# A change to a kernel

A Trainium2 kernel in Tile. Each change is traced through the code before it is run; then its result is given, and at the end why.

## The inputs

From the reference program:

~~~python
D_MODEL = 2048
BATCH = 1
SEQ = 256
DEPTH = 1
CHUNK = 64
Q_BLOCK = 128
ROPE_THETA = 500000.0
EPS = 1e-6
NEG_INF = -1e30
N_BRANCHES = 2
MLA_HEADS = 8
MLA_NOPE = 128
MLA_ROPE = 64
MLA_V = 128
MLA_Q_RANK = 512
MLA_KV_RANK = 256
DSA_HEADS = 8
DSA_KV_HEADS = 2
DSA_GROUP = DSA_HEADS // DSA_KV_HEADS
DSA_HEAD_DIM = 128
DSA_ROT = DSA_HEAD_DIM // 4
IDX_HEADS = 16
IDX_DIM = 64
IDX_ROT = IDX_DIM // 4
DSA_TOPK_MAX = 256
PEER_HEADS = 8
PEER_N_KEYS = 128
PEER_N_EXPERTS = PEER_N_KEYS * PEER_N_KEYS
PEER_KEY_DIM = 128
PEER_TOPK = 16
PEER_TOKEN_BLOCK = 128
IN_SIZES = (
    MLA_Q_RANK,
    MLA_KV_RANK,
    MLA_ROPE,
    DSA_HEADS * DSA_HEAD_DIM,
    DSA_KV_HEADS * DSA_HEAD_DIM,
    DSA_KV_HEADS * DSA_HEAD_DIM,
    IDX_HEADS * IDX_DIM,
    IDX_DIM,
    IDX_HEADS,
    N_BRANCHES * D_MODEL,
)
IN_WIDTH = sum(IN_SIZES)
D_MIX = D_MODEL
MLSTM_WIDTH = D_MIX // 2
MLSTM_HEADS = 4
MLSTM_HEAD_DIM = MLSTM_WIDTH // MLSTM_HEADS
MLSTM_CHUNK = 128
CONV_WIDTH = 4
def setup_inputs(seed=0):
    out = dict(first_inputs(seed))
    for name, value in second_inputs(seed + 1).items():
        if name != "x":
            out[name + "_2"] = value
    return out
def setup_inputs(seed=0):
    import zlib
    import numpy as np
    out = dict(_drawn_inputs(seed))
    spreads = {}
    factors = {}
    for name, (base, spread) in spreads.items():
        noise = np.random.default_rng([zlib.crc32(name.encode()), seed]).standard_normal(out[name].shape)
        drawn = base * np.exp(spread * noise) if base else spread * noise
        out[name] = __import__('jax').numpy.asarray(drawn.astype(out[name].dtype))
    for name, factor in factors.items():
        out[name] = (out[name] * factor).astype(out[name].dtype)
    return out
~~~

## The kernel

This version passes the check below. Parts that the changes do not touch are left out, as marked.

~~~python
from contextlib import ExitStack
import numpy as np
import concourse.bass as bass
import concourse.tile as tile
from concourse import mybir
dt = mybir.dt
F32, F32R, F16, U32, I32 = dt.float32, dt.float32r, dt.float16, dt.uint32, dt.int32
AF = mybir.ActivationFunctionType
OP = mybir.AluOpType
AX = mybir.AxisListType
P = 128
T = 256
TB = 2
D = 2048
KD = D // P
EPS = 1e-6
LOW = -3.0e38
SOON = 800
class Halves:
    def __init__(self, tiles, h):
        self.tiles, self.h = tiles, h
    def __getitem__(self, at):
        i, a = divmod(at[1].start, self.h)
        return self.tiles[i][at[0], a:a + at[1].stop - at[1].start]
class Ctx:
    def __init__(self, ctx, tc):
        self.tc, self.nc = tc, tc.nc
        nc = self.nc
        pool = lambda name, bufs, **kw: ctx.enter_context(tc.tile_pool(name=name, bufs=bufs, **kw))
        self.const = pool("const", 1)
# ... lines 31 to 36 stand in the diff
        nc.gpsimd.memset(self.pad3.tile([P, 112], F32, name="pad"), 0.0)
        self.ps = pool("psum", 2, space=bass.MemoryType.PSUM)
        it = self.const.tile([P, P], F32, name="iota_f")
        nc.gpsimd.iota(it, pattern=[[1, P]], base=0, channel_multiplier=-1,
                       allow_small_or_imprecise_dtypes=True)
        self.diff = it
        self.ident = self.const.tile([P, P], F32, name="ident")
        nc.vector.tensor_scalar(self.ident, it, 0.0, None, op0=OP.is_equal)
        self.iota = self.const.tile([P, P], F16, name="iota_h")
        nc.gpsimd.iota(self.iota, pattern=[[1, P]], base=0, channel_multiplier=0,
                       allow_small_or_imprecise_dtypes=True)
        self.half_pi = self.const.tile([P, 1], F32, name="half_pi")
        nc.vector.memset(self.half_pi, float(np.pi / 2))
        self.x = self.state.tile([P, TB, D], F32, name="x")
        self.sq = self.small.tile([P, TB, 4], F32, name="x_sq")
        self.sq2 = self.small.tile([P, TB, 4], F32, name="x_sq2")
        self.twice, self.first, self.normed, self.done, self.fused = False, {}, {}, set(), {}
# ... lines 54 to 58 left out
        self.lo = [None, None]
# ... lines 60 to 66 left out
    def load_x(self, src, tb):
        for c in range(4):
            cc = slice(c * 512, (c + 1) * 512)
            self.nc.sync.dma_start(self.x[:, tb, cc], src[tb * P:(tb + 1) * P, cc])
            self.square(self.x[:, tb, cc], self.sq[:, tb, c:c + 1])
    def square(self, src, dst):
        junk = self.ps.tile([P, 512], F32, name="ps_u", bufs=2)
        self.nc.scalar.activation(junk, src, AF.Square, accum_out=dst)
    def add_x(self, tb, c, ps, last=True):
        xx = self.x[:, tb, c * 512:(c + 1) * 512]
        self.nc.vector.tensor_tensor(xx, xx, ps, op=OP.add)
        if last:
            self.square(xx, self.sq[:, tb, c:c + 1])
    def sum_sq(self, tb, sq):
        ss = self.small.tile([P, 1], F32, name="ss", bufs=4)
        self.nc.vector.tensor_reduce(ss, sq[:, tb], AX.X, OP.add)
        return ss
    def gain(self, g, pool, tag, bufs):
        gb = pool.tile([P, D], F32, name="gain", tag=tag, bufs=bufs)
        self.nc.gpsimd.dma_start(gb, bass.AP(tensor=g.tensor, offset=g.offset, ap=[[0, P], [1, D]]))
        return gb
    def normed_cols(self, tb, c):
        if tb not in self.normed:
            self.normed[tb] = self.wp.tile([P, D], F32, name="normed", tag="big", bufs=2)
        return self.normed[tb][:, c * 512:(c + 1) * 512]
    def ahead(self, eng, tb, c, gb):
        cc = slice(c * 512, (c + 1) * 512)
        eng.tensor_tensor(self.normed_cols(tb, c), self.x[:, tb, cc], gb[:, cc], op=OP.mult)
        self.done.add((tb, c))
    def norm_begin(self, tb):
        v = self.nc.vector
        ss = self.sum_sq(tb, self.sq)
        if self.twice:
            s2 = self.sum_sq(tb, self.sq2)
            e = self.small.tile([P, 1], F32, name="rs_e", bufs=2)
            v.tensor_scalar(e, ss, EPS / D, EPS * EPS, op0=OP.mult, op1=OP.add)
            rs = self.rsqrt(s2, 1.0 / D, e)
            self.first[tb] = ss
        else:
            rs = self.rsqrt(ss, 1.0 / D)
        for c in range(4):
# ... lines 108 to 111 left out
            elif (tb, c) not in self.done:
                v.tensor_scalar(n, self.x[:, tb, cc], rs, None, op0=OP.mult)
            elif c % 2:
                self.nc.scalar.activation(n, n, AF.Copy, scale=rs)
            else:
                v.tensor_scalar(n, n, rs, None, op0=OP.mult)
            self.done.discard((tb, c))
    def step(self, n):
        self.credit = min(self.credit, 0.0) + n
        idle = 0
        while self.credit > 0 and idle < len(self.bg):
            lane = self.bg.pop(0)
            try:
                with self.behind(self.lo[0]), self.behind(self.lo[1]):
# ... lines 126 to 131 left out
    def pin(self, lane):
        while True:
            while self.hold:
                yield 0
            with self.behind(self.lo[0]), self.behind(self.lo[1]):
# ... lines 137 to 139 left out
            yield took
    def lane(self):
        chain = []
        def run():
            while True:
                while not chain:
                    yield 0
                x = chain.pop(0)
                if x is None:
                    return
                yield from x
        self.bg.append(run())
        return chain
    def drain(self):
        while self.bg:
            self.credit = 0.0
# ... lines 156 to 170 stand in the diff
            nc.scalar.copy(hi[i], raw[i])
        for i in range(2):
            m = max(0, min(h, (2 - i) * h - pool))
            if m < h:
                self.lo[1] = nc.gpsimd.tensor_tensor(lo[i][:, m:], raw[i][:, m:], hi[i][:, m:].bitcast(F32), op=OP.subtract)
            if m:
                self.lo[0] = nc.vector.tensor_tensor(lo[i][:, :m], raw[i][:, :m], hi[i][:, :m].bitcast(F32), op=OP.subtract)
        return Halves(hi, h), Halves(lo, h)
    def products(self, items, left, half=None):
        def mm(out, w, h, start, stop):
            a, b = (w, h) if left else (h, w)
            self.last_mm = self.nc.tensor.matmul(out, lhsT=a, rhs=b, start=start, stop=stop)
        for i, (out, w, h, start, stop) in enumerate(items):
            mm(out, w[0], h[0], start, False)
            mm(out, w[0], h[1], False, False)
            if half and 4 * i >= 3 * len(items):
                half()
# ... lines 188 to 193 stand in the diff
        self.products([(ps[tb], (cut(wh, j), cut(wl, j)), (hh[:, k, tt(tb)], hl[:, k, tt(tb)]), k == first, k == last)
                       for j, k in enumerate(ks) for tb in tbs], False, half)
    def lead_products(self, ps, tiles, hh, hl, kg, n):
        for tb in range(TB):
            for i, (wh, wl) in enumerate(tiles):
                self.row_products(ps, wh, wl, hh, hl, range(i * kg, (i + 1) * kg), n, (tb,))
    def lead_cols(self, src, hh, hl, dst):
        tiles = [self.weights(src[i], pool=(2048, 1024)[i]) for i in range(2)]
        ps = [self.ps.tile([P, T], F32, name="ps_u", bufs=2) for _ in range(TB)]
        self.lead_products(ps, tiles, hh, hl, 8, T)
        pt = self.ps.tile([P, 2, T], F32, name="ps_g", bufs=2)
        for tb in range(TB):
            r = self.two.tile([P, T], F32, name="lead", tag="two_a", bufs=2)
            self.nc.scalar.copy(r, ps[tb])
            for i in range(2):
                self.nc.tensor.transpose(pt[:, i, tb * P:(tb + 1) * P], r[:, i * P:(i + 1) * P], self.ident)
        for i in range(2):
            dst(i, pt[:, i])
    def split(self, hi, lo, src):
        self.nc.scalar.copy(hi, src)
        return self.nc.vector.tensor_tensor(lo, src, hi.bitcast(F32), op=OP.subtract)
    def rstd(self, src, n, name):
        nc = self.nc
        junk = self.ps.tile([P, 512], F32, name="ps_u", bufs=2)
        ss = self.small.tile([P, 1], F32, name=name, tag="rs", bufs=2)
        nc.scalar.activation(junk[:, :n], src, AF.Square, accum_out=ss)
# ... lines 220 to 226 stand in the diff
        v.tensor_scalar(m, m, -0.5, None, op0=OP.mult)
        for _ in range(3):
            v.scalar_tensor_tensor(q, r, m, r, op0=OP.mult, op1=OP.mult)
            self.last = v.scalar_tensor_tensor(r, q, 1.5, r, op0=OP.add, op1=OP.mult)
# ... lines 231 to 241 stand in the diff
                for c in range(4):
                    ps = self.ps.tile([P, 4, P], F32, name="ps_v", bufs=4)
                    for j in range(4):
                        self.nc.tensor.transpose(ps[:, j], n[:, (4 * c + j) * P:(4 * c + j + 1) * P], self.ident)
                    kk = slice(4 * c, 4 * c + 4)
                    split = self.split(hh[:, kk, tt], hl[:, kk, tt], ps)
        if self.twice:
            def scale():
                for tb in range(TB):
                    with self.behind(split):
                        r = self.rsqrt(self.first[tb], 1.0 / D)
                    for c in range(4):
                        o = self.x[:, tb, c * 512:(c + 1) * 512]
                        with self.behind(split):
                            self.nc.vector.tensor_scalar(o, o, r, None, op0=OP.mult)
                        yield 0.4
            self.bg.append(scale())
            self.twice = False
        return hh, hl
# ... lines 261 to 268 stand in the diff
GS = 2.0 ** 15
def peer(K, wq, keys, u, v, g_out, g_next=None, dst=None, later=None):
    nc, ctx = K.nc, ExitStack()
    nq = wq.shape[0]
    split_heads = nq == NH
# ... lines 274 to 284 stand in the diff
    idx = rp.tile([P, TB, 2 * NH, SEL], U32, name="idx")
    def top16(vals, idx, s):
        nc.vector.max(vals[:, 0:8], s)
        nc.vector.max_index(idx[:, 0:8], vals[:, 0:8], s)
        nc.vector.match_replace(s, vals[:, 0:8], s, LOW)
        nc.vector.max(vals[:, 8:16], s)
        nc.vector.max_index(idx[:, 8:16], vals[:, 8:16], s)
    def first_tops(S, hp):
        for tb in range(TB):
            top16(vals[:, tb, hp], idx[:, tb, hp], S[:, tb])
            yield 1.0
    def cols(ps, w):
        K.products([(ps, [p[:, k * P:(k + 1) * P] for p in w], (hh[:, k], hl[:, k]), k == 0, k == KD - 1)
                    for k in range(KD)], True)
    chain = K.lane()
    def scores(q, qt):
        halves = 2 if split_heads else 1
        sp = [K.ps.tile([P, TB, P], F32, name="ps_g", bufs=2) for _ in range(halves)]
# ... lines 303 to 306 left out
                    nc.tensor.matmul(sp[h][:, tb], lhsT=qt[h * 64:(h + 1) * 64, tt],
                                     rhs=kt[h * 64:(h + 1) * 64, q], start=True, stop=True)
            else:
                nc.tensor.matmul(sp[0][:, tb], lhsT=qt[:, tt], rhs=kt[:, q % 2], start=True, stop=True)
        for h in range(halves):
            S = rp.tile([P, TB, P], F32, name="scores", bufs=2)
            nc.scalar.copy(S, sp[h])
            chain.append(first_tops(S, halves * q + h))
    def query(q, ps):
        qt = rp.tile([P, T], F32, name="qT", bufs=2)
        nc.scalar.copy(qt, ps)
        scores(q, qt)
    K.lead_cols(wq, hh, hl, query)
    K.step(3.0 if split_heads else 2.0)
    for q in range(2, nq):
        w = K.weights(wq[q], pool=QP)
        ps = K.ps.tile([P, T], F32, name="ps_u", bufs=2)
# ... lines 324 to 329 stand in the diff
    def routing(tb):
        v3, i3 = vals[:, tb], idx[:, tb]
        idf = i3.bitcast(F32)
        nc.vector.tensor_copy(idf, i3)
        v4 = v3.rearrange("p (h two) k -> p h two k", two=2)
        i4 = idf.rearrange("p (h two) k -> p h two k", two=2)
        cand = K.wp.tile([P, NH, NC], F32, name="cand", tag="big", bufs=2)
        o = 0
        for a0, n, m in RECTS:
            B = [P, NH, n, m]
            nc.vector.tensor_tensor(cand[:, :, o:o + n * m].rearrange("p h (a b) -> p h a b", a=n),
                                    v4[:, :, 0, a0:a0 + n, None].to_broadcast(B),
                                    v4[:, :, 1, None, 0:m].to_broadcast(B), op=OP.add)
            o += n * m
        yield 1.1
        tv = rp.tile([P, NH, SEL], F32, name="tv")
        ti = rp.tile([P, NH, SEL], U32, name="ti")
        for h in range(NH):
            top16(tv[:, h], ti[:, h], cand[:, h])
            yield 0.7
        new = lambda name, d=F32: rp.tile([P, NH, SEL], d, name=name)
        dif = new("dif")
        nc.vector.tensor_tensor(dif, tv, tv[:, :, 0:1].to_broadcast([P, NH, SEL]), op=OP.subtract)
        nc.scalar.activation(dif, dif, AF.Exp)
        p_, m1, ms, m3 = new("pos"), new("m1"), new("ms"), new("m3")
        pu, su, au = tv.bitcast(U32), ti, ms.bitcast(U32)
# ... lines 356 to 370 left out
        sm = rp.tile([P, NH], F32, name="sm")
        v.tensor_reduce(sm, dif, AX.X, OP.add)
        v.reciprocal(sm, sm)
        G = dif
# ... lines 375 to 377 left out
        for half, pf in enumerate((p_, m1)):
            oh = K.wp.tile([P, NH, SEL, SEL], F32, name="oh", tag="big", bufs=2)
# ... lines 380 to 386 left out
        idx2 = rp.tile([P, 2, HK], F32, name="idx2")
# ... lines 388 to 390 left out
        ps = K.ps.tile([P, 4, P], F32, name="ps_g", bufs=2)
# ... lines 392 to 395 left out
        nc.scalar.copy(i1T[:, tt], ps[:, 0])
        nc.scalar.copy(i2T[:, tt], ps[:, 1])
        nc.scalar.activation(gh[:, tt], ps[:, 2], AF.Copy, scale=GS)
        v.scalar_tensor_tensor(gl[:, tt], ps[:, 2], GS, gh[:, tt], op0=OP.mult, op1=OP.subtract)
        ready[tb] = True
        yield 0.5
    NJ = 64
    TG = 8
    st = {}
    def gates(r, on_pool):
        def prepare(t0):
            oh1 = K.two.tile([P, TG, P], F16, name="oh1", tag="two_a", bufs=2)
            for t in range(TG):
                e = nc.gpsimd if t < on_pool else nc.vector
                one = e.tensor_scalar(oh1[:, t], K.iota, i1T[:, t0 + t:t0 + t + 1], None, op0=OP.is_equal)
                if t < on_pool:
                    K.lo[1] = one
            oh2 = rp.tile([P, TG, NJ], F16, name="oh2", bufs=2)
            b2 = lambda a: a[:, t0:t0 + TG, None].to_broadcast([P, TG, NJ])
            nc.vector.tensor_tensor(oh2, K.iota[:, None, r * NJ:(r + 1) * NJ].to_broadcast([P, TG, NJ]),
                                    b2(i2T), op=OP.is_equal)
# ... lines 417 to 423 stand in the diff
            for t in range(TG):
                nc.tensor.matmul(ps[:, t], lhsT=oh1[:, t], rhs=rh[:, t], start=True, stop=False)
                nc.tensor.matmul(ps[:, t], lhsT=oh1[:, t], rhs=rl[:, t], start=False, stop=True)
            for q in range(4):
                nd = min(max(st["done"] - 16 * q, 0), 16)
                src = lambda a, b: ps[:, :, 16 * q + a:16 * q + b].rearrange("p t j -> p j t")
                dst = lambda a, b: st["A"][q][:, a:b, t0:t0 + TG]
                if nd:
                    nc.vector.scalar_tensor_tensor(dst(0, nd), src(0, nd), 1.0 / GS, dst(0, nd),
                                                   op0=OP.mult, op1=OP.mult)
                if nd < 16:
                    nc.scalar.activation(dst(nd, 16), src(nd, 16), AF.Copy, scale=1.0 / GS)
            st["groups"] = t0 // TG + 1
        last = None
        for t0 in range(0, T, TG):
            while not ready[t0 // P]:
                if last:
                    use(*last)
# ... lines 442 to 448 stand in the diff
            last = (t0,) + new
        use(*last)
        yield 0.9
    chain += [routing(0), routing(1), None]
    for r in range(2):
        st.update(done=0, groups=0, A=[rp.tile([P, 16, T], F32, name="acts", tag="acts", bufs=4) for _ in range(4)])
# ... lines 455 to 475 stand in the diff
        if later is not None:
            K.bg.append(K.pin(later(rp)))
            later = None
        K.hold = False
        end = r == 1
        ext = {}
        for dh in range(2):
            acc = [[K.ps.tile([P, 512], F32, name="ps_v", bufs=4) for _ in range(2)] for _ in range(TB)]
            def tile_v(jp):
                a = st["A"][jp // 8][:, (2 * jp) % 16:(2 * jp) % 16 + 2]
                ch = K.two.tile([P, 2, T], F32R, name="coef_hi", tag="two_a", bufs=2)
                cl = K.two.tile([P, 2, T], F32R, name="coef_lo", tag="two_b", bufs=2)
                K.split(ch, cl, a)
                wh, wl = K.weights(v[dh, r * NJ // 2 + jp])
                def mm(tbs, cs):
                    at = lambda jj, c: slice(jj * 1024 + c * 512, jj * 1024 + (c + 1) * 512)
                    tt = lambda tb: slice(tb * P, (tb + 1) * P)
                    K.products([(acc[tb][c], (wh[:, at(jj, c)], wl[:, at(jj, c)]), (ch[:, jj, tt(tb)], cl[:, jj, tt(tb)]),
                                 jp == 0 and jj == 0, jp == NJ // 2 - 1 and jj == 1)
                                for jj in range(2) for tb in tbs for c in cs], False)
# ... lines 496 to 508 left out
            def first_half():
                ext["g"] = K.gain(g_out, rp, "acts", 4)
                if dst is None:
                    ext["g2"] = K.gain(g_next, rp, "acts", 4)
                    ext["sum"] = rp.tile([P, TB, 1024], F32, name="sum", tag="acts", bufs=4)
# ... lines 514 to 523 left out
            for jp in range(NJ // 2 - tail):
                tile_v(jp)(range(TB), range(2))
                K.step(2.0)
                if pair and jp == 25:
# ... lines 528 to 531 left out
            mms = [tile_v(jp) for jp in range(NJ // 2 - tail, NJ // 2)]
            K.last = None
            for tb in range(TB):
                after = K.last_mm if pair and tb else None
# ... lines 536 to 545 left out
                if pair and dst is not None:
                    rs = K.rsqrt(K.sum_sq(tb, K.sq), 1.0 / D)
                    for c in (2, 0, 3, 1):
                        cc = slice(c * 512, (c + 1) * 512)
                        o = K.x[:, tb, cc]
                        if c < 2:
                            nc.scalar.activation(o, o, AF.Copy, scale=rs)
# ... lines 553 to 560 left out
def two_pi_parts(scale, n=4):
    from fractions import Fraction
    pi2 = Fraction(628318530717958647692528676655900576839433879875021, 10 ** 50)
    rest, parts = pi2 * Fraction(scale), []
    for _ in range(n):
# ... lines 566 to 574 left out
def reduce_angle(K, r, n, scales=TWO_PI_SCALES):
# ... lines 576 to 583 left out
def mix1(K, I):
# ... lines 585 to 588 left out
    ps_g = lambda shape: K.ps.tile(shape, F32, name="ps_g", bufs=2)
    ps_u = lambda shape: K.ps.tile(shape, F32, name="ps_u", bufs=2)
    ps_v = lambda shape: K.ps.tile(shape, F32, name="ps_v", bufs=4)
    nc.gpsimd.memset(wt([P, 8], "pad", 1), 0.0)
    grow = b8([P, D], "gain_row")[0:1]
# ... lines 594 to 596 left out
    gb = b8([P, D], "gain")
# ... lines 598 to 601 left out
    K.fine = 2
    tiles = []
    for tb in range(TB):
        K.load_x(I["x"], tb)
        if tb == 0:
            for c in range(4):
                cc = slice(c * 512, (c + 1) * 512)
                ps = ps_v([P, 512])
                nc.tensor.matmul(ps, lhsT=ones, rhs=grow[:, cc], start=True, stop=True)
                if c < 2:
                    nc.vector.tensor_tensor(K.normed_cols(0, c), K.x[:, 0, cc], ps, op=OP.mult)
                    K.done.add((0, c))
                else:
                    K.fused[0, c] = ps
                nc.scalar.copy(gb[:, cc], ps)
        tiles.append(K.weights(I["in_cq"][tb], pool=1024))
# ... lines 618 to 622 left out
    hh, hl = K.norm_T()
# ... lines 624 to 626 left out
    posi = K.two.tile([NF, T], I32, name="posi", tag="two_a", bufs=2)
    pap = I["positions"]
    nc.gpsimd.dma_start(posi, bass.AP(tensor=pap.tensor, offset=pap.offset, ap=[[0, NF], [1, T]]))
    gq = K.two.tile([P, 512], F32, name="gq", tag="two_b", bufs=2)
    nc.gpsimd.dma_start(gq, bass.AP(tensor=I["mla_q_norm_g"].tensor, offset=I["mla_q_norm_g"].offset, ap=[[0, P], [1, 512]]))
    gkv = K.two.tile([P, 256], F32, name="gkv", tag="two_b", bufs=2)
    nc.gpsimd.dma_start(gkv, bass.AP(tensor=I["mla_kv_norm_g"].tensor, offset=I["mla_kv_norm_g"].offset, ap=[[0, P], [1, 256]]))
    fsel = K.wp.tile([NF, 2, 3, P], F32, name="rope_sel", tag="big", bufs=2)
# ... lines 635 to 637 left out
    def tables():
        buf = K.wp.tile([NF, 4, T], F32, name="angles", tag="big", bufs=2)
# ... lines 640 to 645 left out
        nc.scalar.activation(c, n, AF.Sin, bias=K.half_pi[0:NF], scale=-1.0)
        yield 2
        for kind in range(3):
            ps = ps_g([P, 2, T])
            for k, src in enumerate((c, s)):
                nc.tensor.matmul(ps[:, k], lhsT=fsel[:, k, kind], rhs=src, start=True, stop=True)
            nc.scalar.copy(cosF[:, kind], ps[:, 0])
            nc.scalar.copy(sinF[:, kind], ps[:, 1])
            yield 1
    def rows(src, n, kg, step=2):
        ps = [(ps_g if tiles else ps_v)([P, 512]) for _ in range(TB)]
        if tiles:
            K.lead_products([p[:, :n] for p in ps], tiles, hh, hl, kg, n)
        for i in range(len(tiles), KD // kg):
            wh, wl = K.weights(src[i], kg * n)
            K.row_products([p[:, :n] for p in ps], wh, wl, hh, hl, range(i * kg, (i + 1) * kg), n)
# ... lines 662 to 666 left out
    def cols(out, w, off, nk, bh, bl):
        K.products([(out, [p[:, off + k * P:off + (k + 1) * P] for p in w], (bh[:, k], bl[:, k]), k == 0, k == nk - 1)
                    for k in range(nk)], True)
    def norm_rows(ps, n, g, dst):
        nk = n // P
        nms = []
        for tb in range(TB):
            r = K.rstd(ps[tb][:, :n], n, "rs")
            nm = K.two.tile([P, 512], F32, name="normed", tag="two_a", bufs=2)[:, :n]
            nc.vector.scalar_tensor_tensor(nm, ps[tb][:, :n], r, g, op0=OP.mult, op1=OP.mult)
            nms.append(nm)
        def rest():
            for tb, nm in enumerate(nms):
                pt = ps_g([P, 4, P])
                for i in range(nk):
                    nc.tensor.transpose(pt[:, i], nm[:, i * P:(i + 1) * P], K.ident)
                K.split(dst[:, 0, :, tb * P:(tb + 1) * P], dst[:, 1, :, tb * P:(tb + 1) * P], pt[:, :nk])
        K.defer(rest)
    def rope(dst, ps, kinds):
        raw = K.two.tile([P, T], F32, name="rope_raw", tag="two_a", bufs=2)
        nc.scalar.copy(raw, ps)
        m = wt([P, T], "rope_m", 3, tag="one")
        n = 64 if kinds == (1,) else P
        for a in range(0, n, 32):
            kind = kinds[a * len(kinds) // P]
            b = slice(a ^ 32, (a ^ 32) + 32)
            nc.vector.tensor_tensor(m[a:a + 32], raw[b], sinF[b, kind], op=OP.mult)
        for i, kind in enumerate(kinds):
            r = slice(i * P // len(kinds), (i + 1) * P // len(kinds))
            nc.gpsimd.tensor_tensor(dst[r], raw[r], cosF[r, kind], op=OP.mult)
# ... lines 697 to 703 left out
    ps = rows(I["in_kv"], 272, 4, 3)
    norm_rows(ps, 256, gkv, ckvT)
    for tb in range(TB):
        nc.scalar.activation(iw[:, tb], ps[tb][:, 256:272], AF.Copy, scale=0.25)
    ps = rows(I["in_dv"], 256, 8)
    for tb in range(TB):
        nc.scalar.copy(dv[:, tb], ps[tb][:, :256])
# ... lines 711 to 716 left out
    def in_t(i):
        w = K.weights(I["in_t"][i])
        ps = ps_u([P, T])
        cols(ps, w, 0, KD, hh, hl)
        K.flush()
        return ps
    both = K.two.tile([P, T], F32, name="k_both", tag="two_a", bufs=2)
    rope(both, in_t(0), (0, 2))
    for dst, src in ((kpe, 0), (kix, 64)):
        for i in range(2):
            for a in range(0, 64, 32):
                nc.scalar.copy(dst[64 * i + a:64 * i + a + 32, i], both[src + a:src + a + 32])
    qn = b8([P, 8, T], "q_nope")
    qp = K.wp.tile([P, 4, T], F32, name="q_pe", tag="big", bufs=2)
    for i in range(3):
        w = K.weights(I["uq"][i])
        for c in range(4):
            ps = ps_u([P, T])
            cols(ps, w, c * 512, 4, cqT[:, 0], cqT[:, 1])
            K.flush()
            if i < 2:
                nc.scalar.copy(qn[:, i * 4 + c], ps)
# ... lines 739 to 741 left out
    w = K.weights(I["uk"])
    for c in range(8):
        ps = ps_u([P, T])
        cols(ps, w, c * 256, 2, ckvT[:, 0], ckvT[:, 1])
        K.flush()
        nc.scalar.copy(kn[:, c], ps)
    va = b8([P, TB, 1024], "v_mla")
    w = K.weights(I["uv"])
    for tb in range(TB):
        tt = slice(tb * P, (tb + 1) * P)
        for c in range(2):
            ps = ps_v([P, 512])
            K.products([(ps, [p[:, k * 1024 + c * 512:k * 1024 + (c + 1) * 512] for p in w],
                         (ckvT[:, 0, k, tt], ckvT[:, 1, k, tt]), k == 0, k == 1) for k in range(2)], False)
            nc.scalar.copy(va[:, tb, c * 512:(c + 1) * 512], ps)
    def attention(dst, scores, V, scale, bias):
        for hp in range(4):
            pT = wt([P, 2, TB, T], "probsT", 1, tag="four")
            for tb in range(TB):
                n = (tb + 1) * P
                S = ps_v([P, 2, T])
# ... lines 763 to 765 left out
                e = K.two.tile([P, 2, T], F32, name="probs", tag="two_b", bufs=2)
                if bias is None:
                    m64 = S[:, :, n - 64:n]
                    nc.vector.tensor_tensor(m64, m64, mask[:, 0, None, 64:P].to_broadcast([P, 2, 64]), op=OP.add)
                    src = S
                else:
                    src = wt([P, 2, T], "biased", 1)
                    nc.vector.tensor_tensor(src[:, :, :n], S[:, :, :n],
                                            bias[:, tb, None, :n].to_broadcast([P, 2, n]), op=OP.add)
                mx = wt([P, 2], "mx")
                nc.vector.tensor_reduce(mx, src[:, :, :n], AX.X, OP.max)
                nc.vector.tensor_scalar(mx, mx, -scale, None, op0=OP.mult)
                yield 1
                sm = wt([P, 2], "sm")
                for h in range(2):
                    nc.scalar.activation(e[:, h, :n], src[:, h, :n], AF.Exp, bias=mx[:, h:h + 1], scale=scale,
# ... lines 782 to 786 left out
                tp = ps_v([P, 2, TB, P])
# ... lines 788 to 790 left out
                nc.scalar.copy(pT[:, :, :tb + 1, tb * P:(tb + 1) * P], tp[:, :, :tb + 1])
                yield 1
            o = ps_v([P, 2, T])
# ... lines 794 to 798 left out
            nc.scalar.copy(dst[:, 2 * hp:2 * hp + 2], o)
# ... lines 800 to 808 left out
    iq = K.wp.tile([P, 8, T], F32, name="iq", tag="big", bufs=2)
# ... lines 810 to 816 left out
    def indexer():
        for tb in range(TB):
            n = (tb + 1) * P
            acc = wt([P, T], "index", 1)[:, :n]
            for h in range(16):
                ps = ps_v([P, T])
                nc.tensor.matmul(ps[:, :n], lhsT=iq[:, h // 2, tb * P:(tb + 1) * P], rhs=kix[:, h % 2, :n],
                                 start=True, stop=True)
                rl = wt([P, T], "relu", 3, tag="one")
                nc.scalar.activation(rl[:, :n], ps[:, :n], AF.Relu, scale=0.125)
                nc.vector.scalar_tensor_tensor(acc, rl[:, :n], iw[:, tb, h:h + 1],
# ... lines 828 to 850 left out
    mg = wt([P, KD, T], "merged", 1)
    def gate(i, dst):
        w = K.weights(I["in_gates"][i])
        ps = ps_u([P, T])
        cols(ps, w, 0, KD, hh, hl)
        nc.scalar.activation(dst, ps, AF.Sigmoid)
    for i in range(KD):
# ... lines 858 to 861 left out
    for src in (oa, ob):
        hi, lo = b8([P, 8, T], "o_hi", F32R), b8([P, 8, T], "o_lo", F32R)
        K.split(hi, lo, src)
        oT.append((hi, lo))
    for i in range(KD):
        g1 = wt([P, T], "gate1", 3, tag="one")
        gate(KD + i, g1)
        w = K.weights(I["w_ab"][i])
        ps = ps_v([P, 2, T])
        for b in range(2):
            cols(ps[:, b], w, b * 1024, 8, *oT[b])
# ... lines 873 to 876 left out
    mh, ml = K.hT(0)
# ... lines 878 to 881 left out
def out_proj(K, src, hh, hl, gb, order=(0, 1, 2, 3), groups=((0,), (1,), (2,), (3,)), ready=None):
    nc = K.nc
    for group in groups:
        end = group[-1] == 3
        bank = lambda j: dict(name="ps_v", bufs=4) if j < 2 else dict(name="ps_u", bufs=2)
        ps = {c: [K.ps.tile([P, 512], F32, **bank(j)) for _ in range(TB)] for j, c in enumerate(group)}
        def tile_o(c, i):
            wh, wl = K.weights(src[c * 4 + i])
            def mm(*tbs):
                K.row_products(ps[c], wh, wl, hh, hl, range(4 * i, 4 * i + 4), 512, tbs, 4 * order[0], 4 * order[-1] + 3)
# ... lines 892 to 899 left out
        for c, i in seq[:len(seq) - pair]:
            if ready and c == 0:
                ready(i)
# ... lines 903 to 943 left out
def s5_prepare(K, I, dram):
    return lambda rp: _s5_prepare(K, I, dram, rp)
def _s5_prepare(K, I, dram, rp):
    nc, v, g = K.nc, K.nc.vector, K.nc.gpsimd
    prm = K.wp.tile([P, 64, NB], F32, name="s5_prm", tag="big", bufs=2)
    slot = iter(range(64))
    new = lambda n=1: (lambda s: prm[:, s[0]:s[0] + n] if n > 1 else prm[:, s[0]])([next(slot) for _ in range(n)])
    lr, li, dt_ = new(), new(), new()
    g.dma_start(prm[:, 0:3], I["s5_lam"])
    t, x, th, ar, ai, den, fr, fi = (new() for _ in range(8))
    iscr = new().bitcast(I32)
    mag, c, s = (new() for _ in range(3))
    first = new(16)
    pw = [(first[:, 2 * k], first[:, 2 * k + 1]) for k in range(8)]
    A, G = [(new(4), new(4)) for _ in range(2)]
# ... lines 959 to 967 left out
    nc.scalar.activation(c, t, AF.Sin, bias=K.half_pi, scale=-1.0)
    at = lambda z, k: (z[0][:, k], z[1][:, k])
    v.tensor_tensor(A[0][:, 0], mag, c, op=OP.mult)
    v.tensor_tensor(A[1][:, 0], mag, s, op=OP.mult)
    ai = A[1][:, 0]
    v.tensor_scalar(ar, A[0][:, 0], 1.0, None, op0=OP.subtract)
# ... lines 974 to 978 left out
    fr, fi = at(G, CH - 1)
# ... lines 980 to 998 left out
    for k in range(1, CH):
        yield from cmul(at(A, k), at(A, (k - 1) // 2), at(A, k // 2))
        yield from cmul(at(G, CH - 1 - k), (fr, fi), at(A, k - 1))
# ... lines 1002 to 1007 left out
    for k in range(1, 8):
        (a, b), (a2, b2) = pw[k - 1], pw[k]
# ... lines 1010 to 1012 left out
        v.scalar_tensor_tensor(b2, a, 2.0, b, op0=OP.mult, op1=OP.mult)
        yield 1.8
        v.tensor_tensor(t, a2, a2, op=OP.mult)
        v.tensor_tensor(x, b2, b2, op=OP.mult)
# ... lines 1017 to 1020 left out
        v.tensor_tensor(b2, b2, t, op=OP.mult)
        yield 1.3
    W = K.wp.tile([P, 2, 1024], F32, name="s5_work", tag="big", bufs=2)
# ... lines 1024 to 1038 left out
    for i in range(8):
# ... lines 1040 to 1045 left out
        for part, k, op in ((0, 1, OP.subtract), (1, 0, OP.add)):
            g.tensor_tensor(tab[:, part], big(part), fine(0), op=OP.mult)
            g.tensor_tensor(tm, big(k), fine(1), op=OP.mult)
            g.tensor_tensor(tab[:, part], tab[:, part], tm, op=op)
        dk = rp.tile([P, 4, CN], F32, name="s5_decay", tag="scores", bufs=2)
# ... lines 1051 to 1056 left out
    def expand(e, i, out, a, z, tmp, conj):
        B = [P, 4, CH, 32]
        tm = tmp.rearrange("p (b k r) -> p b k r", b=4, k=CH)
        aa = lambda part: a[:, :, part, None, :].to_broadcast(B)
        zz = lambda part: z[part][:, :, 4 * i:4 * i + 4].rearrange("p k b -> p b k")[:, :, :, None].to_broadcast(B)
        for part, op in ((0, OP.add if conj else OP.subtract), (1, OP.subtract if conj else OP.add)):
            e.tensor_tensor(out[:, :, part], aa(0), zz(part), op=OP.mult)
            yield 0.9
            e.tensor_tensor(tm, aa(1), zz(1 - part), op=OP.mult)
            yield 0.9
            e.tensor_tensor(out[:, :, part], out[:, :, part], tm, op=op)
# ... lines 1068 to 1071 left out
    def inputs(i):
        bc = rp.tile([P, 2, 4, 2, 32], F32, name="s5_bc", tag=("vals", "idx")[i % 2])
        g.dma_start(bc, I["s5_bc"][i])
        dg = rp.tile([P, 4, 32], F32, name="s5_dg", tag="scores", bufs=2)
        g.dma_start(dg, I["s5_dg"][i])
        return bc, dg
    ahead = inputs(0)
    yield 1
    for i in range(8):
        bc, dg = ahead
        yield from expand(v, i, w1, bc[:, 0], G, spare, True)
        for _ in expand(g, i, w2, bc[:, 1], A, spare2, False):
            pass
        yield 1
        pt = K.ps.tile([P, 4, P], F32, name="ps_g", bufs=2)
        for k in range(4):
            nc.tensor.transpose(pt[:, k], flat[:, k], K.ident)
        kc = K.ps.tile([P, 4, 32], F32, name="ps_g", bufs=2)
        for q in range(4):
            for part in range(2):
                nc.tensor.matmul(kc[:, q], lhsT=flat[:, 2 * q + part], rhs=bc[:, 1, q, part],
                                 start=part == 0, stop=part == 1)
        yield 1
        nc.scalar.copy(flat[:, 0:4], pt)
        ks = rp.tile([P, 4, 32], F32, name="s5_kc", tag="qT", bufs=2)
        v.tensor_tensor(ks, kc, dg, op=OP.add)
        pt = K.ps.tile([P, 4, P], F32, name="ps_g", bufs=2)
        for k in range(4):
            nc.tensor.transpose(pt[:, k], flat[:, 4 + k], K.ident)
        yield 1
        nc.scalar.copy(flat[:, 4:8], pt)
        g.dma_start(dram["w2"][i], W[:, 1])
        if i < 7:
            ahead = inputs(i + 1)
        yield 1
        g.dma_start(dram["w1"][i], flat.rearrange("p n f -> p (n f)"))
        g.dma_start(dram["kc"][i], ks.rearrange("p q o -> p (q o)"))
    dram["done"] = True
def s5_dram(K, ctx):
    dp = ctx.enter_context(K.tc.tile_pool(name="s5_dram", bufs=1, space=bass.MemoryType.DRAM))
    tile = lambda name, *shape: dp.tile(list(shape), F32, name="s5_" + name)
    return dict(w1=tile("w1", 8, P, 1024), w2=tile("w2", 8, P, 1024), kc=tile("kc", 8, P, P), tab=tile("tab", 8, P, 768),
                u=tile("u", 8, P, T), y=tile("y", 2, P, T), done=False)
def mix2(K, I, dram):
# ... lines 1116 to 1119 left out
    ps_g = lambda shape: K.ps.tile(shape, F32, name="ps_g", bufs=2)
    ps_u = lambda shape: K.ps.tile(shape, F32, name="ps_u", bufs=2)
    ps_v = lambda shape: K.ps.tile(shape, F32, name="ps_v", bufs=4)
    while not dram["done"]:
        K.credit = 0.0
        K.step(1)
    hh, hl = K.norm_T()
    def load(shape, name, src, tag=None):
        t = wt(shape, name, tag=tag) if tag != "big" else K.wp.tile(shape, F32, name=name, tag="big", bufs=2)
        nc.gpsimd.dma_start(t, src)
        return t
    w1 = K.wp.tile([P, 2, 4, 2, P], F32, name="s5_w1", tag="big", bufs=2)
    w2 = K.wp.tile([P, 2, 4, 2, P], F32, name="s5_w2", tag="big", bufs=2)
    in_q, in_k = wt([P, 2048], "s5_q", tag="qT"), wt([P, 2048], "s5_k", tag="kT")
# ... lines 1134 to 1146 left out
    v.tensor_scalar(maskT, K.diff, 0.0, NEG, op0=OP.is_lt, op1=OP.mult)
    def in_cols(src):
        w = K.weights(src, pool=CP)
        ps = ps_u([P, T])
        items = [(ps, [p[:, k * P:(k + 1) * P] for p in w], (hh[:, k], hl[:, k]), k == 0, k == KD - 1) for k in range(KD)]
# ... lines 1152 to 1155 left out
    have = dict(u=0, ys=0)
# ... lines 1157 to 1170 left out
    def s5_in(i):
        px = X[i] = ps_v([P, 2, 4, CN])
        for q in range(4):
            for part in range(2):
                pe.matmul(px[:, part, q], lhsT=w1[:, i % 2, q, part], rhs=us[i % 5][:, q], start=True, stop=True)
    def s5_scan(i):
# ... lines 1177 to 1181 left out
        xt = K.two.tile([P, 2, T], F32, name="s5_xt", tag="two_a", bufs=2)
        v.tensor_tensor(xt[:, 0], m1[:, 0], m2[:, 1], op=OP.subtract)
        v.tensor_tensor(xt[:, 1], m2[:, 0], m1[:, 1], op=OP.add)
        st = wt([P, 2, T], "m1", 2)
        for part in range(2):
            v.tensor_tensor_scan(st[:, part], tab[:, 2], xt[:, part], 0.0, op0=OP.mult, op1=OP.add)
        m3 = wt([P, 2, T], "m2", 2)
        m4 = K.two.tile([P, 2, T], F32, name="s5_m4", tag="two_a", bufs=2)
        g.tensor_tensor(m3, st, cb, op=OP.mult)
        v.tensor_tensor(m4, st, sb, op=OP.mult)
        s = S[i] = K.two.tile([P, 2, 4, CN], F32, name="s5_s", tag="two_b", bufs=2)
# ... lines 1193 to 1195 left out
    def s5_y(i):
        s, j = S.pop(i), i % 5
        Y = ps_v([P, 4, CN])
        for q in range(4):
            pe.matmul(Y[:, q], lhsT=kt[j][:, q].rearrange("p s o -> p (s o)"), rhs=us[j][:, q], start=True, stop=False)
            for part in range(2):
                pe.matmul(Y[:, q, 1:], lhsT=w2[i % 3][:, q, part], rhs=s[:, part, q, 0:CN - 1], start=False, stop=part == 1)
        yy = wt([P, T], "s5y", 2)
        act.activation(yy, Y.rearrange("p q t -> p (q t)"), AF.Gelu)
# ... lines 1205 to 1211 left out
    def s5_glu(i):
        ab = ps_g([P, 2, T])
        for part in range(2):
            pe.matmul(ab[:, part], lhsT=glu[:, i, part], rhs=yT[:, i % 2], start=True, stop=True)
# ... lines 1216 to 1242 left out
    def u_in(i, ps):
        act.copy(uT[:, i].rearrange("p (s c) -> p s c", s=CH), steps(ps))
# ... lines 1245 to 1249 left out
    K.lead_cols(I["in2_u"], hh, hl, u_in)
# ... lines 1251 to 1258 left out
    for c in range(3):
        ps = [ps_u([P, 512]) for _ in range(TB)]
        for i in range(4):
            wh, wl = K.weights(I["in2_v"][c * 4 + i], 4 * 344, pool=VP)
            K.row_products([p[:, :344] for p in ps], wh, wl, hh, hl, range(4 * i, 4 * i + 4), 344, half=lambda: K.step(SS))
            K.step(SS)
        for tb in range(TB):
            a = c * 344
            while a < min((c + 1) * 344, 1024):
                h, o = divmod(a, 256)
                n = min(256 - o, (c + 1) * 344 - a)
                act.copy(va[:, tb, h, o:o + n], ps[tb][:, a - c * 344:a - c * 344 + n])
# ... lines 1271 to 1273 left out
    def gates():
# ... lines 1275 to 1277 left out
        ps = ps_g([4, 2, T])
# ... lines 1279 to 1281 left out
        act.copy(li, ps[:, 0])
        act.copy(x, ps[:, 1])
# ... lines 1284 to 1325 left out
        act.copy(col[:, 0:2], pc[:, 0:2])
        act.activation(col[:, 2:4], pc[:, 2:4], AF.Exp)
        act.copy(col[:, 4], pc[:, 4])
        R.update(nm=x, sint=sint, col=col)
# ... lines 1330 to 1332 left out
    def conv(dst, ps, i):
        y = wt([P, T], "conv_y", 2, tag="s5y")
        act.activation(y, ps, AF.Copy, scale=cw[:, i, 3:4])
# ... lines 1336 to 1339 left out
    def head(h):
# ... lines 1341 to 1347 left out
        pe.matmul(nb[:, 0:T], lhsT=sel[:, h], rhs=R["nm"], start=True, stop=True)
        pe.matmul(nb[:, T:T + P], lhsT=sel[:, h], rhs=R["sint"], start=True, stop=True)
        qs = wt([P, 2, P], "qs", 2, tag="m1")
        v.scalar_tensor_tensor(qs, qT[:, 2 * h:2 * h + 2, P:T], 1.0 / 16,
# ... lines 1352 to 1358 left out
        for i in range(2):
            pc = ps_g([P, 257])
            pe.matmul(pc, lhsT=kw[:, i], rhs=va[:, 0, h], start=True, stop=True)
            act.copy(C0[:, i], pc)
        st = ps_g([P, 2, P])
        for c in range(2):
            cc = slice(c * P, (c + 1) * P)
            for i in range(2):
                pe.matmul(st[:, c], lhsT=kT[:, 2 * h + i, cc], rhs=qT[:, 2 * h + i, cc], start=i == 0, stop=i == 1)
        v.scalar_tensor_tensor(W, st, 1.0 / 16, W, op0=OP.mult, op1=OP.mult)
# ... lines 1369 to 1384 left out
        for num, den in zip(nums, dens):
            hn = wt([P, T], "hn", 2, tag="s5sg")
            ss = wt([P, 1], "ss", 2)
            act.activation(hn, num[:, 0:256], AF.Square, scale=den, accum_out=ss)
# ... lines 1389 to 1391 left out
        for num, den, hn, ss in zip(nums, dens, hns, sss):
            r = K.rsqrt(ss, 1.0 / 256)
            v.tensor_tensor(den, den, r, op=OP.mult)
            act.activation(hn, num[:, 0:256], AF.Copy, scale=den)
# ... lines 1396 to 1404 left out
    ready = dict(h=0)
    def heads():
        for h in range(MH):
            while ready["h"] <= h:
# ... lines 1409 to 1421 left out
        K.credit = 0.0
        K.step(1)
    qT, kT = wt([P, 8, T], "qT"), wt([P, 8, T], "kT")
    for h in range(MH):
        for i in range(4):
            dst = (qT if i < 2 else kT)[:, 2 * h + i % 2]
            conv(dst, in_cols(I["in2_qk"][4 * h + i]), 4 * h + i)
            K.step(SQ)
        ready["h"] = h + 1
    ch, cl = K.hT(0)
    def before(i):
# ... lines 1433 to 1435 left out
        src, k = (ys, 8) if i >= 2 else (so, 0)
        K.split(ch[:, 4 * i:4 * i + 4], cl[:, 4 * i:4 * i + 4], src[:, 4 * i - k:4 * i - k + 4])
    K.drain()
    out_proj(K, I["w_out_2"], ch, cl, K.gain(I["norm2_g"], mp, "qT", 1), (2, 3, 0, 1), ((0, 1, 2), (3,)), before)
# ... lines 1440 to 1498 left out
def layout2(a):
# ... lines 1500 to 1512 left out
    st = lambda x: x.reshape(32, 128).T
    o["s5_lam"] = np.ascontiguousarray(np.stack([st(get("s5_lambda_re_2")), st(get("s5_lambda_im_2")),
                                                 st(np.repeat(get("s5_log_dt_2")[:, None], 64, 1))], 1))
    bc = np.zeros((2, 64, 2, 32, 2, 2, 16), np.float32)
    for part, n in enumerate(("re", "im")):
        b, c = get(f"s5_b_{n}_2").reshape(32, 2, 64, 16), get(f"s5_c_{n}_2").reshape(32, 2, 16, 64)
        for g in range(2):
            bc[g, :, 0, :, part, g] = b[:, g].transpose(1, 0, 2)
            bc[g, :, 1, :, part, g] = c[:, g].transpose(2, 0, 1)
# ... lines 1522 to 1527 left out
    gl = np.zeros((8, 16, 8, 2, 8, 16), np.float32)
    for g in range(8):
        gl[g, :, :, :, g, :] = x[:, g].transpose(1, 0, 2, 3)
    o["s5_glu"] = gl.reshape(128, 8, 2, 128)
# ... lines 1532 to 1558 left out
        K = Ctx(ctx, tc)
# ... lines 1560 to 1565 left out
def kernel(**inputs):
# ... lines 1567 to 1570 left out
    I = {n: nc.dram_tensor("in_" + n, a.shape, dt.from_np(a.dtype), kind="ExternalInput").ap() for n, a in arrays.items()}
    out = nc.dram_tensor("out", (T, D), F32, kind="ExternalOutput").ap()
# ... lines 1573 to 1575 left out
    return r.results[0]["out"].reshape(1, T, D)
~~~

## The check

Each version is built for the chip and then run in the instruction-level simulator with its race detector on. The run must end, and the outputs must be finite and agree with the reference within bounds. A version can fail by a data race, a semaphore race, a deadlock, NaN or inf, wrong values, a read of memory that it has not written, or a refusal by the build. The simulator fills memory that was never written with NaN and refuses most reads of bytes that still belong to an earlier tile. Tile gives a tile its slot at its first write; tiles of one tag take their slots in the order in which the code first writes them, while other ready work may be reordered; a deadlock over slots is found when the kernel is built.

## Change 1, to the kernel above

~~~diff
--- before.py
+++ after.py
@@ -31,6 +31,7 @@
         self.small = pool("small", 1)
         self.state = pool("state", 1)
         self.wp = pool("weights", 2)
+        self.ring, self.slot = self.wp.tile([P, 4 * (D // 2) + 8], F32R, name="w_lo", bufs=1), 0
         self.two = pool("pairs", 2)
         self.pad3 = pool("pad3", 1, side="right")
         self.top = pool("hT", 1, side="right")
@@ -156,15 +157,18 @@
             self.step(1)
     def behind(self, ins):
         return self.tc.issue_after(getattr(ins, "ins", ins)) if ins is not None else ExitStack()
-    def weights(self, src, n=D, pool=0):
+    def weights(self, src, n=D, pool=0, shift=8):
         with self.behind(self.last if self.fine > 0 else None):
-            return self.weights_now(src, n, pool)
-    def weights_now(self, src, n, pool):
+            return self.weights_now(src, n, pool, shift)
+    def weights_now(self, src, n, pool, shift):
         nc = self.nc
         self.fine -= 1
         h = n // 2
-        raw, hi, lo = ([self.wp.tile([P, D // 2], d, name=nm, bufs=4)[:, :h] for _ in range(2)]
-                       for nm, d in (("w_raw", F32), ("w_hi", F32R), ("w_lo", F32R)))
+        raw, hi = ([self.wp.tile([P, D // 2], d, name=nm, bufs=4)[:, :h] for _ in range(2)]
+                   for nm, d in (("w_raw", F32), ("w_hi", F32R)))
+        at = [(self.slot + i) % 4 * (D // 2) + shift for i in range(2)]
+        lo = [self.ring[:, a:a + h] for a in at]
+        self.slot += 2
         for i in range(2):
             nc.sync.dma_start(raw[i], src[:, i * h:(i + 1) * h])
         for i in range(2):
@@ -188,6 +192,12 @@
                 half = None
         for out, w, h, start, stop in items:
             mm(out, w[1], h[0], False, stop)
+    def wide_products(self, ps, w, both):
+        for k in range(KD):
+            self.nc.tensor.matmul(ps, lhsT=w[0][:, k * P:(k + 1) * P], rhs=both[:, :, k], start=k == 0, stop=k == KD - 1)
+        for k in range(KD):
+            self.last_mm = self.nc.tensor.matmul(ps[:, 1], lhsT=w[1][:, k * P:(k + 1) * P], rhs=both[:, 0, k],
+                                                 start=False, stop=k == KD - 1, skip_group_check=True)
     def row_products(self, ps, wh, wl, hh, hl, ks, n, tbs=range(TB), first=0, last=KD - 1, half=None):
         cut = lambda p, j: p[:, j * n:(j + 1) * n]
         tt = lambda tb: slice(tb * P, (tb + 1) * P)
@@ -220,7 +230,7 @@
         return self.rsqrt(ss, 1.0 / n)
     def rsqrt(self, ss, scale, eps=EPS):
         v = self.nc.vector
-        m, q, r = (self.small.tile([P, 1], F32, name=nm, bufs=3) for nm in ("rs_m", "rs_q", "rs_r"))
+        m, q, r = (self.small.tile([P, 1], F32, name=nm, bufs=n) for nm, n in (("rs_m", 2), ("rs_q", 3), ("rs_r", 3)))
         v.tensor_scalar(m, ss, scale, eps, op0=OP.mult, op1=OP.add)
         v.tensor_scalar(q.bitcast(I32), m.bitcast(I32), 1, None, op0=OP.logical_shift_right)
         v.tensor_scalar(r.bitcast(I32), q.bitcast(I32), -1.0, float(0x5f3759df), op0=OP.mult, op1=OP.add)
@@ -231,11 +241,11 @@
         return r
     def hT(self, shift=8):
         both = self.top.tile([P, 2 * KD * T + 8], F32R, name="hT")[:, shift:shift + 2 * KD * T]
-        both = both.rearrange("p (two k t) -> p two k t", two=2, k=KD)
-        return both[:, 0], both[:, 1]
-    def norm_T(self):
+        self.both = both.rearrange("p (two k t) -> p two k t", two=2, k=KD)
+        return self.both[:, 0], self.both[:, 1]
+    def norm_T(self, shift=8):
         with self.tc.high_priority(SOON):
-            hh, hl = self.hT()
+            hh, hl = self.hT(shift)
             for tb in range(TB):
                 n = self.normed.pop(tb)
                 tt = slice(tb * P, (tb + 1) * P)
@@ -261,8 +271,8 @@
 SEL = 16
 QP = 1536
 UP = 1280
-S0 = 2.8
-S1 = 2.0
+S0 = 2.4
+S1 = 1.6
 G0 = 6
 NH = 8
 HK = NH * SEL
@@ -274,11 +284,11 @@
     rp = ctx.enter_context(K.tc.tile_pool(name="route", bufs=1))
     kt = rp.tile([P, keys.shape[1], P], F32, name="keysT", tag="acts", bufs=4)
     nc.gpsimd.dma_start(kt, keys)
-    hh, hl = K.norm_T()
+    hh, hl = K.norm_T(0)
+    both = K.both
     i1T = rp.tile([P, T], F32, name="i1T")
     i2T = rp.tile([P, T], F16, name="i2T")
     gh = rp.tile([P, T], F16, name="g_hi")
-    gl = rp.tile([P, T], F16, name="g_lo")
     iota16 = rp.tile([P, SEL], F32, name="iota16")
     nc.vector.tensor_copy(iota16, K.iota[:, :SEL])
     vals = rp.tile([P, TB, 2 * NH, SEL], F32, name="vals")
@@ -324,6 +334,8 @@
         cols(ps, w)
         query(q, ps)
         K.step(3.0 if split_heads else 2.0)
+    gl = rp.tile([P, T], F32, name="g_lo", tag="qT", bufs=2)
+    part = rp.tile([P, T], F32, name="part", tag="qT", bufs=2)
     ready = [False] * TB
     RECTS = ((0, 1, 16), (1, 3, 8), (4, 4, 4), (8, 8, 2))
     NC = sum(n * m for _, n, m in RECTS)
@@ -417,7 +429,8 @@
             rh = rp.tile([P, TG, NJ], F16, name="rh", bufs=2)
             rl = rp.tile([P, TG, NJ], F16, name="rl", bufs=2)
             nc.vector.tensor_tensor(rh, oh2, b2(gh), op=OP.mult)
-            nc.vector.tensor_tensor(rl, oh2, b2(gl), op=OP.mult)
+            for t in range(TG):
+                nc.scalar.activation(rl[:, t], oh2[:, t], AF.Copy, scale=gl[:, t0 + t:t0 + t + 1])
             return oh1, rh, rl
         def use(t0, oh1, rh, rl):
             ps = K.ps.tile([P, TG, NJ], F32, name="ps_g", bufs=2)
@@ -442,7 +455,7 @@
                     last = None
                 yield 0
             new = prepare(t0)
-            yield 1.8 + 0.17 * (TG - on_pool)
+            yield 1.2 + 0.17 * (TG - on_pool)
             if last:
                 use(*last)
                 yield 0.9
@@ -455,21 +468,23 @@
         K.bg.append(gates(r, 8 if r else G0))
         K.hold = True
         for jp in range(NJ // 2):
-            ps = K.ps.tile([P, 2, T], F32, name="ps_u", bufs=2)
             for jj in range(2):
                 if jp == NJ // 2 - 1 and jj:
                     K.fine = 3
-                w = K.weights(u[r * NJ + jp * 2 + jj], pool=0 if r or ready[0] else UP)
-                cols(ps[:, jj], w)
+                ps = K.ps.tile([P, 2, T], F32, **(dict(name="ps_v", bufs=4) if jj else dict(name="ps_u", bufs=2)))
+                w = K.weights(u[r * NJ + jp * 2 + jj], pool=0 if r or ready[0] else UP, shift=0)
+                K.wide_products(ps, w, both)
+                nc.scalar.copy(part, ps[:, 1])
+                nc.vector.tensor_tensor(ps[:, 0], ps[:, 0], part, op=OP.add)
+                a = st["A"][jp // 8][:, (2 * jp) % 16 + jj]
+                tg = st["groups"] * TG
+                if tg:
+                    nc.scalar.activation(ps[:, 0, :tg], ps[:, 0, :tg], AF.Gelu)
+                    nc.vector.tensor_tensor(a[:, :tg], a[:, :tg], ps[:, 0, :tg], op=OP.mult)
+                if tg < T:
+                    nc.scalar.activation(a[:, tg:], ps[:, 0, tg:], AF.Gelu)
+                st["done"] = 2 * jp + jj + 1
                 K.step(1.5 if r else S1 if ready[1] else S0)
-            a = st["A"][jp // 8][:, (2 * jp) % 16:(2 * jp) % 16 + 2]
-            tg = st["groups"] * TG
-            if tg:
-                nc.scalar.activation(ps[:, :, :tg], ps[:, :, :tg], AF.Gelu)
-                nc.vector.tensor_tensor(a[:, :, :tg], a[:, :, :tg], ps[:, :, :tg], op=OP.mult)
-            if tg < T:
-                nc.scalar.activation(a[:, :, tg:], ps[:, :, tg:], AF.Gelu)
-            st["done"] = 2 * jp + 2
         while st["groups"] < T // TG:
             K.credit = 0.0
             K.step(1)
~~~

### Trace

1. The diff, hunk by hunk.
 - `Ctx`: one tile `w_lo` [P, 4104] F32R, `bufs=1`, in `wp`, plus a counter `slot`.
 - `weights_now`: `lo` becomes two slices of that ring at `(slot+i)%4*1024+shift`; `slot += 2`.
 - `wide_products`: new matmuls into a [P,2,T] PSUM tile.
 - `rsqrt`: `rs_m` goes from 3 buffers to 2.
 - `hT`/`norm_T`: `self.both` is kept and `shift` passed through.
 - `S0`, `S1` fall.
 - `peer`: `norm_T(0)`; `gl` leaves its F16 tile and becomes F32 under tag `qT`; `part` is new under tag `qT`, `bufs=2`.
 - `gates`: `rl` is made by eight ScalarE activations; the yield falls from 1.8 to 1.2.
 - u loop: one PSUM tile per `jj`, alternating `ps_u` and `ps_v`; a copy to `part`, an add, Gelu, multiply; `done` counts singly.

2. Ring space. Before, `w_lo` took 4 × 4096 = 16384 bytes; now 4104 × 4 = 16416, so 32 more. `rs_m` gives back one small tile, and the route pool loses the 512-byte F16 `gl`. The two new tiles are 1024 bytes each, the size of `qT` [P, T] F32, so that tag does not grow. Growth is negligible.

3. Does the ring overwrite live weights? Call 0 with shift 8 writes columns 8..1032 and 1032..2056; call 1 writes 2056..3080 and 3080..4104; call 2 returns to 8. With shift 0 a call uses 0..2048 or 2048..4096. A shift-0 call on 2048..4096 beside a shift-8 call on 8..2056 overlaps its neighbour by 8 columns. That would corrupt only if the neighbour were read later in program order. The u loop runs `K.weights` then `K.wide_products` at once, so each tile is consumed before the next write; `lead_cols` holds two calls, both with shift 8. Tile orders overlapping accesses to one tile. The last slice ends at 4104, within bounds. Closed.

4. `wide_products`. `both[:, :, k]` is [P, 2, 256], N = 512, one bank: the output is 2 × 256 × 4 = 2048 bytes. First pass: half 0 gets wh·hh, half 1 gets wh·hl. Only k = 0 has `start`, which clears the bank's bits and writes every column. The second pass adds wl·hh to `ps[:, 1]` with `start=False`; the bits there are set, so it accumulates (the Trainium skill's PSUM page: `last_mm` has no effect on hardware). The sum of halves is the three-product result. Right.

5. Evacuation. `nc.scalar.copy(part, ps[:, 1])` and then VectorE `ps[:, 0] + part`: one PSUM input, one SBUF input, a 4-byte PSUM output. Legal. Gelu in place on PSUM, then `a` times PSUM. For jp = 0, jj = 0: tg = 0, `a[:, 0:]` gets Gelu. Later, when `use` runs with `done` = n, it multiplies j < n and copies j ≥ n. `done` is set before `K.step`, and `tg` is read with no step in between, so each element gets one of the two. Right for odd `done` as well, since `nd` is any integer from 0 to 16.

6. `rl`: eight activations read F16 `oh2[:, t]` and an F32 [P,1] scale from `gl`, and write F16. Legal. `gl` is written in `routing` before `ready[tb]`, and `prepare` follows `ready`. The value is gh's remainder, as before. Closed. `rs_m` lives only within one `rsqrt`; two buffers suffice.

7. PSUM tags: `ps_v` has four slots; the u loop uses one per odd `jj`, and `acc` takes four later. The u tiles have all their reads before that. Closed.

8. Tag `qT`, two slots. Who takes it? First the `query` tiles, whose last readers are the score matmuls. Next `part` (first written in u trip jp = 0) and `gl` (first written in `routing(0)`). Both are created once per `peer`, outside `for r in range(2)`. `part` is used through trip jp = 31, jj = 1 of r = 1; `gl` is read by `prepare` in `gates(1, 8)`. So both slots are occupied into the r = 1 u loop.

9. Does anyone else write that tag meanwhile? `_s5_prepare` has `ks = rp.tile([P, 4, 32], F32, name="s5_kc", tag="qT", bufs=2)`, in the same pool, `rp`, through `later(rp)`. It is appended after the u loop of r = 0 (`K.bg.append(K.pin(later(rp)))`), and `K.hold = False` lets it run in the v loops of r = 0. Before the change the tag was dead by then, since `qT` ended with the queries.

10. Does `ks` come before r = 1 in code order? The v loops of r = 0 make about 2 × 32 steps of 2.0, some 128 credits less the tail. Printed costs ahead of the first `ks`: seven powers at 1.8 + 1.3 = 21.7, six `cmul` calls, the table loop, then at least 3.6 of expand plus a few yields of 1. Some yields and the body of `pin` are left out, so the exact trip cannot be formed; the printed costs suggest the first `ks`, and several later trips at about 10 each, fall within r = 0.

11. Consequence, i = 0: `v.tensor_tensor(ks, kc, dg, ...)` needs a `qT` slot. A slot frees only when every accessor of `gl` or of `part` is done, which includes instructions written later, in r = 1. `kc` holds one of the two `ps_g` slots until `ks` reads it. At i = 1 the first `pt` uses the other slot and frees it, then the second `kc` takes it and its `ks` waits too. Both `ps_g` slots are now held.

12. Can r = 1 go ahead by reordering? `gates(1)` needs `K.ps.tile(..., name="ps_g", bufs=2)` in `use`, written after those. Without `use`, `rl` and `rh` (two buffers) fill after two groups, so the remaining reads of `gl` never come. `part` is equally held: the u loop's `a[:, :tg]` multiplies need results from `use`, and with those stuck its PSUM tiles are not released. So `ks` waits for `gl` or `part`, they wait for `use`, `use` waits for `ps_g`, and `ps_g` waits for `ks`: a cycle.

13. Forecast. The arithmetic, the ring and the operands hold. The fault expected is the slot cycle over `qT` and `ps_g`, found when the kernel is built. The remaining doubt is whether the background work reaches two `ks` writes before r = 1, which hangs on unprinted yields; were it all later, `gl` and `part` would already be dead and the kernel would pass.

Verdict before the run: it deadlocks (chance of passing: 17 in 100).

### Result

The version deadlocked.

~~~text
DeadlockException: Deadlock detected!
Tile s5_dg_14820 (needed by I-14821, InstDMACopy from kernel.py::1091) is waiting for a slot of tag 'scores' of pool 'route' (bufs=2); all of that tag's slots are held by s5_dg_14358, s5_dg_14588.
Tile s5_kc_14539 (needed by I-14540, InstTensorTensor from kernel.py::1112) is waiting for a slot of tag 'qT' of pool 'route' (bufs=2); all of that tag's slots are held by g_lo_7376, part_7377.
Tile ps_g_14761 (needed by I-14762, InstMatmult from kernel.py::1107) is waiting for a slot of tag 'ps_g' (without tag= or offset=, a tile's tag is its name) of pool 'psum' (bufs=2); all of that tag's slots are held by ps_g_14529, ps_g_14756.
Tile oh1_15116 (needed by I-15117, InstTensorScalarPtr from kernel.py::422) is waiting for a slot of tag 'two_a' of pool 'pairs' (bufs=2); all of that tag's slots are held by oh1_14958, oh1_15026.
Tile rh_15127 (needed by I-15129, InstTensorTensor from kernel.py::431) is waiting for a slot of tag 'rh' (without tag= or offset=, a tile's tag is its name) of pool 'route' (bufs=2); all of that tag's slots are held by rh_14969, rh_15037.
Tile rl_15128 (needed by I-15130, InstActivation from kernel.py::433) is waiting for a slot of tag 'rl' (without tag= or offset=, a tile's tag is its name) of pool 'route' (bufs=2); all of that tag's slots are held by rl_14970, rl_15038.
Tile oh2_15357 (needed by I-15358, InstTensorTensor from kernel.py::427) is waiting for a slot of tag 'oh2' (without tag= or offset=, a tile's tag is its name) of pool 'route' (bufs=2); all of that tag's slots are held by oh2_15125, oh2_15265.
Tile ps_u_15532 (needed by I-15543, InstMatmult from kernel.py::197) is waiting for a slot of tag 'ps_u' (without tag= or offset=, a tile's tag is its name) of pool 'psum' (bufs=2); all of that tag's slots are held by ps_u_15208, ps_u_15370.
[cut]
~~~

## Trying a fix

Steps 8 to 12 found it. `s5_kc_14539` waits on tag `qT`, held by `g_lo_7376` and `part_7377`; `ps_g_14529` and `ps_g_14756` match the held `ps_g` pair. The message is cut. `ks` needs a tag free through r = 1; `scores` adds no bytes.

~~~diff
--- before.py
+++ after.py
@@ -1109,5 +1109,5 @@
         yield 1
         nc.scalar.copy(flat[:, 0:4], pt)
-        ks = rp.tile([P, 4, 32], F32, name="s5_kc", tag="qT", bufs=2)
+        ks = rp.tile([P, 4, 32], F32, name="s5_kc", tag="scores", bufs=2)
         v.tensor_tensor(ks, kc, dg, op=OP.add)
         pt = K.ps.tile([P, 4, P], F32, name="ps_g", bufs=2)
~~~

The first writes alternate: `dg`, `ks`, next `dg`, next `ks`. Writing `ks` ends the use of its `dg`, and the store to `dram["kc"]` ends the use of `ks`, so two slots suffice. A `scores` slot holds 1024 bytes, `ks` needs 512, and no total grows. `gl` and `part` keep `qT`. Remaining risk lies in unprinted users of `scores` and in a fault of the ring or wide products that the deadlock hid. Chance of passing: 82 in 100.

The patched version passed the check.

The run confirms that one tag change cures the slot cycle for the check; it ran on no chip. `ks` now shares two `scores` slots with `dg`, which gives up room: each `ks` waits for the preceding store, and the next `dg` for the write of `ks`. The cause likens the message's `ps_g` pair to step 11's: "match the held `ps_g` pair". In fact the pair is a `kc` and the next trip's first `pt`.

## Why change 1 failed

A slot is freed after the last accessor of its tile, and tiles of one tag are first written in code order. Before the change the last tiles on `qT` were those of the queries, dead once their score matmuls had read them, so `ks` found a free slot.

The link through `ps_g` is not the two `kc` tiles of step 11. The first trip's `kc` waits to be read by `ks`. The second trip's first `pt` holds the other slot, because its only reader, `nc.scalar.copy(flat[:, 0:4], pt)`, overwrites the `flat` that the second `kc`'s matmuls have still to read. Those matmuls wait for a slot in their turn. The `use` of r = 1 stands behind them, and the last accesses of `gl` and `part` stand behind `use`.

`scores` breaks the cycle because neither long-lived tile is on it and each of its holders is released within the background work.

On a chip. The build stops while the instructions are being ordered, so no program exists and nothing reaches a chip.

The trace in hindsight. Steps 8, 9 and 12 decided it, with the tag, its holders and the tie to `use`. This statement of step 11 is false: "At i = 1 the first `pt` uses the other slot and frees it, then the second `kc` takes it and its `ks` waits too". That `pt` keeps the slot and the second `kc` waits, so the cycle does not need the two `ks` writes of step 13. Step 13's "were it all later, `gl` and `part` would already be dead" is true: `K.hold = True` keeps `pin` idle through the r = 1 u loop. Step 10 rested on left-out yields and `pin`; the message settles that both trips' `kc` came before the blocked gates of r = 1. The patched version leaves `part`, `gl` and the wide products as the change wrote them.

To carry over. When a change parks long-lived tiles on a shared tag, list every other user of that tag in the pool, background generators included, and, where the new tiles leave no slot free, check that no other tile's first write falls in code order between their first and last accesses while something those accesses need waits for that write.
